# A change to a kernel

A Trainium2 kernel in raw Bass for eight cores. Each change is traced through the code before it is run; then its result is given, and at the end why.

## The inputs

From the reference program:

~~~python
D_MODEL = 2048
BATCH = 1
SEQ = 256
DEPTH = 1
CHUNK = 64
N_META = 16
MIX_DIM = D_MODEL
MLA_HEADS = 8
D_NOPE = 128
D_ROPE = 64
D_QK = D_NOPE + D_ROPE
D_V = 128
Q_RANK = 384
KV_RANK = 512
ROPE_THETA = 10000.0
ATTN_DIM = MLA_HEADS * D_V
Q_BLOCK = 128
CONV_DIM = MIX_DIM - ATTN_DIM
CONV_WIDTH = 3
IN_DIM = Q_RANK + KV_RANK + D_ROPE + 3 * CONV_DIM
PEER_HEADS = 8
N_KEYS = 128
N_EXPERTS = N_KEYS * N_KEYS
D_KEY = 256
D_HALF = D_KEY // 2
PEER_TOPK = 16
PEER_BLOCK = 128
DEEPNORM_ALPHA = (2.0 * DEPTH) ** 0.25
DEEPNORM_BETA = (8.0 * DEPTH) ** -0.25
EPS = 1e-5
NEG_INF = -1e30
kernel_name = "hybrid_mla_shortconv_peer_deepnorm"
_drawn_inputs = setup_inputs
def setup_inputs(seed: int = 0) -> dict:
    key = jax.random.key(seed)
    ks = jax.random.split(key, 24)
    f32 = jnp.float32
    def nrm(k, shape, scale):
        return jax.random.normal(k, shape, f32) * scale
    def gain(k, shape):
        return 1.0 + 0.02 * jax.random.normal(k, shape, f32)
    return {
        "x": nrm(ks[0], (BATCH, SEQ, D_MODEL), 1.0),
        "meta_tokens": nrm(ks[1], (N_META, D_MODEL), 1.0),
        "ln0_g": gain(ks[2], (D_MODEL,)),
        "ln0_b": nrm(ks[3], (D_MODEL,), 0.02),
        "w_in": nrm(ks[4], (DEPTH, D_MODEL, IN_DIM), D_MODEL ** -0.5),
        "q_norm_g": gain(ks[5], (DEPTH, Q_RANK)),
        "kv_norm_g": gain(ks[6], (DEPTH, KV_RANK)),
        "w_uq": nrm(ks[7], (DEPTH, Q_RANK, MLA_HEADS * D_QK), Q_RANK ** -0.5),
        "w_ukv": nrm(ks[8], (DEPTH, KV_RANK, MLA_HEADS * (D_NOPE + D_V)), KV_RANK ** -0.5),
        "conv_w": nrm(ks[9], (DEPTH, CONV_WIDTH, CONV_DIM), CONV_WIDTH ** -0.5),
        "attn_out_g": gain(ks[10], (DEPTH, ATTN_DIM)),
        "conv_out_g": gain(ks[11], (DEPTH, CONV_DIM)),
        "w_o": nrm(ks[12], (DEPTH, MIX_DIM, D_MODEL), MIX_DIM ** -0.5 * DEEPNORM_BETA),
        "ln1_g": gain(ks[13], (DEPTH, D_MODEL)),
        "ln1_b": nrm(ks[14], (DEPTH, D_MODEL), 0.02),
        "peer_w_query": nrm(ks[15], (DEPTH, D_MODEL, PEER_HEADS * D_KEY), D_MODEL ** -0.5),
        "peer_sub_keys": nrm(ks[16], (DEPTH, 2, N_KEYS, D_HALF), D_HALF ** -0.5),
        "peer_u": nrm(ks[17], (DEPTH, N_EXPERTS, D_MODEL), D_MODEL ** -0.5),
        "peer_v": nrm(ks[18], (DEPTH, N_EXPERTS, D_MODEL), DEEPNORM_BETA),
        "ln2_g": gain(ks[19], (DEPTH, D_MODEL)),
        "ln2_b": nrm(ks[20], (DEPTH, D_MODEL), 0.02),
    }
def setup_inputs(seed=0):
    import zlib
    import numpy as np
    out = dict(_drawn_inputs(seed))
    spreads = {}
    factors = {}
    for name, (base, spread) in spreads.items():
        noise = np.random.default_rng([zlib.crc32(name.encode()), seed]).standard_normal(out[name].shape)
        drawn = base * np.exp(spread * noise) if base else spread * noise
        out[name] = __import__('jax').numpy.asarray(drawn.astype(out[name].dtype))
    for name, factor in factors.items():
        out[name] = (out[name] * factor).astype(out[name].dtype)
    return out
~~~

## The kernel

This version passes the check below. Parts that the changes do not touch are left out, as marked.

~~~python
from contextlib import ExitStack
import numpy as np
import concourse.bass as bass
from concourse import mybir
ALU = mybir.AluOpType
ACT = mybir.ActivationFunctionType
AX = mybir.AxisListType
F32 = mybir.dt.float32
U32 = mybir.dt.uint32
P = 128
CORES = 8
D = 2048
KT = D // P
SEQ, META = 256, 16
L = META + SEQ
T = SEQ // CORES
J = P // T
W = D // J
PREV = 2
HEADS, D_NOPE, D_ROPE, D_V = 8, 128, 64, 128
HALF = D_ROPE // 2
D_QK = D_NOPE + D_ROPE
Q_RANK, KV_RANK = 384, 512
QT, KVT = Q_RANK // P, KV_RANK // P
HPG = HEADS // J
CONV_DIM = 1024
CT = CONV_DIM // P
CONV_W = 3
CHUNK = 64
OFF_KR = Q_RANK + KV_RANK
OFF_B = OFF_KR + D_ROPE
OFF_C = OFF_B + CONV_DIM
OFF_H = OFF_C + CONV_DIM
PEER_HEADS, N_KEYS, D_HALF, TOPK = 8, 128, 128, 16
BATCHES = PEER_HEADS // J
TILES = BATCHES * TOPK
ALPHA = 2.0 ** 0.25
EPS = 1e-5
SCALE = float(D_QK) ** -0.5
NEG = -2.0 ** 100
THETA = 10000.0
KEY_TILES = [(0, P), (P, P), (2 * P, META)]
KV_W = KV_RANK + D_ROPE + Q_RANK
RING = 15
PAIRS = RING // 2
BN = 6
QUARTER_W = W // 4
MOST_W = W - QUARTER_W
WARM_MATMULS = 6
class Columns:
    def __init__(self, *fields):
        self.at, self.width = {}, 0
        for name, n in fields:
            self.at[name] = (self.width, n)
            self.width += n
    def cut(self, array, name, parts=P):
        lo, n = self.at[name]
        return array[0:parts, lo:lo + n]
EARLY = Columns(("ident", P), ("same_token", P), ("block_mask", J), ("ln0_gT", KT), ("ln0_bT", KT),
                ("conv_w", CT * CONV_W), ("conv_g", CT))
ROWS = Columns(("ln0_g", W), ("ln0_b", W), ("kv_g", KV_RANK), ("q_g", Q_RANK), ("attn_g", HPG * D_V), ("mask", L),
               ("ln1_g", W), ("ln1_b", W), ("ln2_g", W), ("ln2_b", W))
MIDDLE = Columns(("key_cos", 3 * HALF), ("key_sin", 3 * HALF), ("q_cos", HALF), ("q_sin", HALF),
                 ("iota", TOPK), ("sub_keys", 2 * N_KEYS))
SPREADS = [(lo, min(512, ROWS.width - lo)) for lo in range(0, ROWS.width, 512)]
ROW_PARTS = J * len(SPREADS)
def order_of_tokens(core):
    own = META + core * T
    first = list(range(own - PREV, own + T))
    return first + [p for p in list(range(META, L)) + list(range(META)) if p not in first]
def constants(core):
# ... lines 72 to 74 left out
    def tables(positions):
        ang = positions.astype(np.float32)[:, None] * inv[None, :]
        return np.cos(ang), np.sin(ang)
# ... lines 78 to 81 left out
    chunk = np.where(pos < META, 0, (pos - META) // CHUNK + 1)
    mask = np.where(chunk <= core * T // CHUNK + 1, 0.0, NEG)
    return {
        "ident": np.eye(P), "same_token": p[:, None] % T == p[None, :] % T,
        "block_mask": p[:, None] // T == np.arange(J)[None, :],
        "mask": np.broadcast_to(mask, (J, L)), "key_cos": key_cos.reshape(P, -1), "key_sin": key_sin.reshape(P, -1),
        "q_cos": q_cos, "q_sin": q_sin, "iota": np.broadcast_to(np.arange(TOPK), (P, TOPK)),
    }
X_ORDER = (2, 0, 1)
STREAM = ([("x", t) for t in X_ORDER]
# ... lines 92 to 94 left out
N_LOADS = len(STREAM)
LATE = (TILES - 2, TILES - 1)
PLACE = {item: n for n, item in enumerate(STREAM)}
def build(nc, x_all, early_in, rows_in, middle_in, weights, peer_uv, out):
    ctx = ExitStack()
    def sb(name, shape, dt=F32):
        return ctx.enter_context(nc.sbuf_tensor(name, shape, dt))
    def sem(name):
        return ctx.enter_context(nc.semaphore(name))
    with ctx:
        ring = sb("ring", [P, RING, D])
        early, middle = sb("early", [P, EARLY.width]), sb("middle", [P, MIDDLE.width])
        rows_sb = sb("rows_sb", [P, ROWS.width])
        hT = sb("hT", [P, KT * L])
        own_h = sb("own_h", [P, W])
        stats, own_stats = sb("stats", [P, 3, J * BN]), sb("own_stats", [P, 2 * BN])
        spread_stats = sb("spread_stats", [P, J * 2 * BN])
        mv = sb("mv", [P, 4, 2])
        std, rstd = sb("std", [P, 4]), sb("rstd", [P, 1])
        ln0_scale = sb("ln0_scale", [P, 3, 2])
        ones, eps = sb("ones", [P, P]), sb("eps", [P, 1])
        y, tap = sb("y", [P, CT, T]), sb("tap", [P, CT, T])
        square = sb("square", [P, KV_RANK])
        mean_sq = sb("mean_sq", [P, 8])
        rms = sb("rms", [P, 8])
        ckv = sb("ckv", [P, 3, KV_RANK])
        krot, rope_a = sb("krot", [P, 3, D_ROPE]), sb("rope_a", [P, D_ROPE])
        cqn, cqT = sb("cqn", [T, Q_RANK]), sb("cqT", [P, QT, T])
        ckvT, krT = sb("ckvT", [P, KVT * L]), sb("krT", [D_ROPE, L])
        qn, qrot, qrope_a = sb("qn", [P, HPG, D_NOPE]), sb("qrot", [P, HPG, D_ROPE]), sb("qrope_a", [P, HPG, D_ROPE])
        qnT, qrT = sb("qnT", [P, HPG, P]), sb("qrT", [D_ROPE, HPG, P])
        qp, qpT = sb("qp", [P, HPG * KV_RANK]), sb("qpT", [P, KVT * HPG * P])
# ... lines 127 to 129 left out
        on, mixA = sb("on", [P, HPG, D_V]), sb("mixA", [P, HPG, P])
# ... lines 131 to 140 left out
        def reuse(buffer, *shapes):
            lo = 0
            for shape in shapes:
                n, names = int(np.prod(shape)), "abc"[:len(shape)]
                yield buffer[:, lo:lo + n].rearrange(f"p ({' '.join(names)}) -> p {' '.join(names)}",
                                                     **dict(zip(names, shape)))
                lo += n
            assert lo <= buffer.shape[1]
        resid, h1, h1_alpha, spread, mixing, sc, sc2, pqT, cand = reuse(
            hT, (W,), (W,), (W,), (J, P), (TILES, T), (2, N_KEYS), (2, N_KEYS), (2, P), (TOPK * TOPK,))
# ... lines 151 to 163 left out
        psum = ctx.enter_context(nc.psum_tensor("psum", [P, 8 * 512], F32))
        ps = [psum[:, b * 512:(b + 1) * 512] for b in range(8)]
        h1_rows = psum[:, 4 * 512:8 * 512]
        out_rows = psum[:, QUARTER_W:QUARTER_W + W]
        out_most, out_rest = out_rows[:, 0:MOST_W], out_rows[:, MOST_W:W]
        ident, same_token = EARLY.cut(early, "ident"), EARLY.cut(early, "same_token")
        landed = [sem(f"landed{s}") for s in range(RING)]
        gathered = [sem(f"gathered{s}") for s in range(PAIRS)]
        late_u_landed = [sem(f"late_u{g}_landed") for g in LATE]
        next_to_last_v_landed, last_v_landed = sem("next_to_last_v_landed"), [sem(f"last_v{h}_landed") for h in range(3)]
        early_loaded, rows_loaded, middle_loaded = sem("early_loaded"), sem("rows_loaded"), sem("middle_loaded")
        blocks_made, rows_spread, rows_copied = sem("blocks_made"), sem("rows_spread"), sem("rows_copied")
        used = {kind: sem(f"{kind}_used") for kind in ("ch", "kvq", "uq", "b", "uk", "uv", "wo", "pq", "u", "v")}
        vec_step = sem("vec_step")
        eps_set, var_ready, rooted = sem("eps_set"), sem("var_ready"), sem("rooted")
        ln0_scaled, x_normed_act, x_normed_dve = sem("ln0_scaled"), sem("x_normed_act"), sem("x_normed_dve")
        own_picked, own_ready = sem("own_picked"), sem("own_ready")
        stats_spread, stats_folded = sem("stats_spread"), sem("stats_folded")
        h_turned, hT_even, hT_odd = sem("h_turned"), sem("hT_even"), sem("hT_odd")
        c_copied, u_ready, u_turned, conv_done = sem("c_copied"), sem("u_ready"), sem("u_turned"), sem("conv_done")
        kv_done, q_parted, meta_parted = sem("kv_done"), sem("q_parted"), sem("meta_parted")
        folded, squared = sem("folded"), sem("squared")
        cq_ready, cq_turned, cqT_ready = sem("cq_ready"), sem("cq_turned"), sem("cqT_ready")
        ckv_ready, krot_ready, k_turned = sem("ckv_ready"), sem("krot_ready"), sem("k_turned")
        kT_act, kT_dve = sem("kT_act"), sem("kT_dve")
        qn_ready, qr_ready, q_turned, qnT_ready, qrT_ready = (sem("qn_ready"), sem("qr_ready"), sem("q_turned"),
                                                              sem("qnT_ready"), sem("qrT_ready"))
        qp_act, qp_dve, qp_turned = sem("qp_act"), sem("qp_dve"), sem("qp_turned")
        qpT_act, qpT_dve = sem("qpT_act"), sem("qpT_dve")
        scored, shifted, exped, p_ready = sem("scored"), sem("shifted"), sem("exped"), sem("p_ready")
        p_turned, pT_copied, pTm_copied = sem("p_turned"), sem("pT_copied"), sem("pTm_copied")
        av_done, av_act, av_dve = sem("av_done"), sem("av_act"), sem("av_dve")
        o_squared, o_summed, o_normed, o_turned, mixA_ready = (sem("o_squared"), sem("o_summed"), sem("o_normed"),
# ... lines 197 to 199 left out
        spread_ready = sem("spread_ready")
        h1_ready, h1_turned, h1T_act, h1T_dve, h1_spread = (sem("h1_ready"), sem("h1_turned"), sem("h1T_act"),
                                                            sem("h1T_dve"), sem("h1_spread"))
        pq_copied, pq_turned, pqT_copied, keyed, sc_copied = (sem("pq_copied"), sem("pq_turned"), sem("pqT_copied"),
# ... lines 204 to 207 left out
        most_done = sem("most_done")
        out_ready, stored = sem("out_ready"), sem("stored")
        def pair(g):
            lo = 2 * (g % PAIRS)
            return ring[:, lo:lo + 2, :].rearrange("p s n -> p (s n)")
        def slot(kind, k, width=D):
            if kind in ("u", "v"):
                return pair(k)[:, 0:D] if kind == "u" else pair(k)[:, D:2 * D]
            return ring[:, PLACE[kind, k] % RING, 0:width]
        def wait_landed(eng, kind, k):
            n = PLACE[kind, k]
            eng.wait_ge(landed[n % RING], 16 * (n // RING + 1))
        def wait_gathered(eng, g):
            eng.wait_ge(gathered[g % PAIRS], 16 * (g // PAIRS + 1))
        def wait_slot_free(eng, n):
            if n >= RING:
                kind, k = STREAM[n - RING]
                if kind == "x":
                    eng.wait_ge(hT_odd, KT // 2)
                else:
                    eng.wait_ge(used[kind], k + 1)
        def wait_pair_free(eng, g):
            if g >= PAIRS:
                eng.wait_ge(used["v"], g - PAIRS + 1)
            else:
                latest = max(n for n in range(N_LOADS) if n % RING in (2 * g, 2 * g + 1))
                kind, k = STREAM[latest]
                eng.wait_ge(used[kind], k + 1)
        spread_banks = (0, 1, 2, 4, 5, 6, 7, 0, 1)
        assert len(spread_banks) == len(SPREADS)
        def ch_part(k, which, g):
            return slot("ch", k).rearrange("p (w g n) -> p w g n", w=2, g=2)[:, which, g]
        def kvq_part(k, lo, n):
            return slot("kvq", k // 2, 2 * KV_W).rearrange("p (k n) -> p k n", k=2)[:, k % 2, lo:lo + n]
        block = ctx.enter_context(nc.Block())
        @block.sync
        def _(sp):
            for n in range(N_LOADS):
                kind, k = STREAM[n]
                wait_slot_free(sp, n)
                if kind == "x":
                    lo, rows_n = KEY_TILES[k]
                    sp.dma_start(ring[0:rows_n, n % RING, :], x_all[lo:lo + rows_n, :]).then_inc(landed[n % RING], 16)
                    if k == X_ORDER[-1]:
                        sp.dma_start(middle[:, :], middle_in[:, :]).then_inc(middle_loaded, 16)
                else:
                    src = weights[kind][k]
                    sp.dma_start(ring[:, n % RING, 0:src.shape[1]], src).then_inc(landed[n % RING], 16)
            sp.wait_ge(out_ready, 1)
            sp.dma_start(out[:, 0:W // 2], resid[:, 0:W // 2]).then_inc(stored, 16)
            sp.wait_ge(stored, 2 * 16)
        @block.gpsimd
        def _(pool):
            pool.wait_ge(early_loaded, 16)
            nc.gpsimd.tensor_copy(row_blocks[:, 0:ROW_PARTS * T].rearrange("p (c t) -> p c t", t=T),
                                  ident[0:ROW_PARTS, 0:ROW_PARTS].unsqueeze(2).to_broadcast([ROW_PARTS, ROW_PARTS, T])
                                  ).then_inc(blocks_made, 1)
            def gather(o, table, index, done):
                pool.indirect_dma_start(o, None, table, bass.IndirectOffsetOnAxis(ap=index, axis=0)).then_inc(done, 16)
            for g in range(LATE[0]):
                if g % TOPK == 0:
                    pool.wait_ge(rows_ready, g // TOPK + 1)
                wait_pair_free(pool, g)
                gather(pair(g), peer_uv[:, :], rows[:, g:g + 1], gathered[g % PAIRS])
            half_rows = peer_uv.rearrange("e (h n) -> (e h) n", h=2)
            quarter_rows = peer_uv.rearrange("e (h n) -> (e h) n", h=4)
            eighth_rows = peer_uv.rearrange("e (h n) -> (e h) n", h=8)
            for i, g in enumerate(LATE):
                wait_pair_free(pool, g)
                gather(slot("u", g), half_rows, late_rows[:, i:i + 1], late_u_landed[i])
            gather(slot("v", LATE[0]), half_rows, late_rows[:, 2:3], next_to_last_v_landed)
            gather(slot("v", LATE[1])[:, 0:D // 2], quarter_rows, late_rows[:, 3:4], last_v_landed[0])
            for h in range(2):
                lo = (2 + h) * D // 4
                gather(slot("v", LATE[1])[:, lo:lo + D // 4], eighth_rows, late_rows[:, 4 + h:5 + h], last_v_landed[1 + h])
        @block.tensor
        def _(pe):
            mm = nc.tensor.matmul
            def rows_of(j, n=T):
                return slice(j * n, (j + 1) * n)
            def fold_stats(bank, count, width):
                pe.wait_ge(stats_spread, count)
                mm(ps[bank][:, 0:width], same_token, spread_stats[:, 0:width], start=True, stop=True
                   ).then_inc(stats_folded, 1)
            def spread_rows(n):
                lo, w = SPREADS[n]
                if spread_banks[n] in spread_banks[:n]:
                    pe.wait_ge(rows_copied, spread_banks.index(spread_banks[n]) + 1)
                mm(ps[spread_banks[n]][:, 0:w], row_blocks[:, n * P:(n + 1) * P], row_chunks[:, 0:w],
                   start=True, stop=True).then_inc(rows_spread, 1)
            pe.wait_ge(early_loaded, 16)
            pe.wait_ge(rows_loaded, 16)
            pe.wait_ge(blocks_made, 1)
            for n in range(len(SPREADS)):
                spread_rows(n)
            pe.wait_ge(x_normed_act, 1)
            for j in range(J):
                last = mm(ps[3][rows_of(j), :], ident[:, PREV:PREV + T], slot("x", 0)[:, j * W:(j + 1) * W],
                          start=True, stop=True)
            last.then_inc(own_picked, 1)
            pe.wait_ge(x_normed_dve, 2)
# ... lines 309 to 316 left out
            def conv_inputs(k):
                pe.wait_ge(hT_even if k % 2 == 0 else hT_odd, k // 2 + 1)
                wait_landed(pe, "ch", k)
                for which in range(2):
                    for g in range(2):
                        last = mm(ps[which][rows_of(g, 64), :], hT[:, k, 0:64], ch_part(k, which, g),
                                  start=k == 0, stop=k == KT - 1)
                last.then_inc(used["ch"], 1)
            def latent(k):
                wait_landed(pe, "kvq", k // 2)
                for t in range(2):
                    mm(ps[4 + t][:, :], hT[:, k, t * P:(t + 1) * P], kvq_part(k, 0, KV_RANK),
                       start=k == 0, stop=k == KT - 1)
                    last = mm(ps[2][:, t * D_ROPE:(t + 1) * D_ROPE], hT[:, k, t * P:(t + 1) * P],
                              kvq_part(k, KV_RANK, D_ROPE), start=k == 0 and t == 0, stop=k == KT - 1 and t == 1)
                if k == KT - 1:
                    last.then_inc(kv_done, 1)
# ... lines 334 to 356 left out
            def gate_b(i):
                wait_landed(pe, "b", i)
                if i == 0:
                    pe.wait_ge(c_copied, 1)
                w = slot("b", i).rearrange("p (k j n) -> p k j n", k=2, j=J)
                for kk in range(2):
                    k = 2 * i + kk
                    for j in range(J):
                        last = mm(ps[0][rows_of(j), 0:CONV_DIM // J], hT[:, k, PREV:PREV + T], w[:, kk, j],
                                  start=k == 0, stop=k == KT - 1)
                last.then_inc(used["b"], 1)
# ... lines 368 to 371 left out
            pe.wait_ge(u_ready, 1)
            mm(ps[1][0:META, 0:D_ROPE], fold_meta, q_part[:, Q_RANK:], start=True, stop=True).then_inc(folded, 1)
            pe.wait_ge(meta_parted, 1)
            mm(ps[6][0:META, :], fold_meta, meta_part, start=True, stop=True).then_inc(folded, 1)
            pe.wait_ge(own_ready, 1)
            for m in range(4):
# ... lines 378 to 436 left out
            for i in range(HPG):
                for m in range(KVT):
                    mm(ps[2 + i][:, 0:L], qpT[:, m, i * P:(i + 1) * P], ckvT[:, m, :], start=m == 0, stop=False)
                mm(ps[2 + i][:, 0:L], qrT[:, i, :], krT[:, :], start=False, stop=True).then_inc(scored, 1)
            pe.wait_ge(b_copied, 1)
            for i in range(2):
# ... lines 443 to 465 left out
            def project(n):
                wait_landed(pe, "wo", n)
                for j in range(J):
                    if n < CT:
                        stat = mixC[:, n, :]
                    else:
                        h = n - CT
                        stat = mixA[:, h % HPG, (h // HPG) * T:(h // HPG + 1) * T]
                    last = mm(ps[1][rows_of(j), :], stat, slot("wo", n)[:, j * W:(j + 1) * W],
                              start=False, stop=n == KT - 1)
                last.then_inc(used["wo"], 1)
            pe.wait_ge(av_act, 1)
            pe.wait_ge(av_dve, 1)
            for i in range(HPG):
                for m in range(KVT):
# ... lines 481 to 483 left out
                    for j in range(J):
                        last = mm(ps[2][rows_of(j), i * D_V:(i + 1) * D_V],
                                  avT[:, m, i * P + j * T:i * P + (j + 1) * T], w[:, HPG * j + i],
                                  start=m == 0, stop=m == KVT - 1)
                    if i == HPG - 1 and m % 2 == 1:
                        last.then_inc(used["uv"], 1)
            mm(ps[1][:, :], ident, own_h[:, :], start=True, stop=False)
            pe.wait_ge(mixC_ready, 1)
            project(0)
            project(1)
            pe.wait_ge(o_squared, 1)
            mm(ps[3][:, 0:1], same_token, mean_sq[:, 4:5], start=True, stop=True).then_inc(o_summed, 1)
            project(2)
            project(3)
            pe.wait_ge(o_normed, 1)
            for i in range(HPG):
                last = nc.tensor.transpose(ps[3][:, P + i * P:P + (i + 1) * P], on[:, i, :], ident)
            last.then_inc(o_turned, 1)
            for n in range(4, CT):
                project(n)
            pe.wait_ge(mixA_ready, 1)
            for n in range(CT, KT):
                project(n)
            fold_stats(3, 1, J * BN)
            pe.wait_ge(h1_ready, 1)
            for m in range(J):
                last = nc.tensor.transpose(ps[2 + m // 2][:, (m % 2) * P:(m % 2 + 1) * P], h1[:, m * P:(m + 1) * P],
                                           ident)
            last.then_inc(h1_turned, 1)
            def query(n):
                wait_landed(pe, "pq", n)
                batch, i = n // (KT // 2), n % (KT // 2)
                w = slot("pq", n).rearrange("p (k j n) -> p k j n", k=2, j=J)
                for kk in range(2):
                    k = 2 * i + kk
                    for j in range(J):
                        last = mm(ps[batch][rows_of(j), 0:2 * D_HALF], h1T[:, k % J, (k // J) * T:(k // J + 1) * T],
                                  w[:, kk, j], start=k == 0, stop=k == KT - 1)
                last.then_inc(used["pq"], 1)
            def turn_query(batch):
                pe.wait_ge(pq_copied, batch + 1)
                if batch:
                    pe.wait_ge(sc_copied, batch)
                for c in range(2):
                    last = nc.tensor.transpose(ps[3][:, c * P:(c + 1) * P], pq[:, c * D_HALF:(c + 1) * D_HALF], ident)
                last.then_inc(pq_turned, 1)
            def score_keys(batch):
                pe.wait_ge(pqT_copied, batch + 1)
                sub = MIDDLE.cut(middle, "sub_keys")
                for c in range(2):
                    last = mm(ps[3][:, (2 + c) * P:(3 + c) * P], pqT[:, c, :], sub[:, c * N_KEYS:(c + 1) * N_KEYS],
                              start=True, stop=True)
                last.then_inc(keyed, 1)
            pe.wait_ge(h1T_act, 1)
# ... lines 538 to 550 left out
            score_keys(1)
            mm(out_most, ident, h1_alpha[:, 0:MOST_W], start=True, stop=False)
            mm(out_rest, ident, h1_alpha[:, MOST_W:W], start=True, stop=False)
            def v_part(g, j, lo, n):
                return slot("v", g).rearrange("p (q j n) -> p j q n", q=4, j=J)[:, j, lo:lo + n]
            for g in range(TILES - 1):
# ... lines 557 to 561 left out
                for j in range(J):
                    mm(out_most[rows_of(j), :], mixing[:, g, :], v_part(g, j, 0, 3), start=False, stop=False)
                for j in range(J):
                    last = mm(out_rest[rows_of(j), :], mixing[:, g, :], v_part(g, j, 3, 1), start=False, stop=False)
                last.then_inc(used["v"], 1)
                if g == LATE[0] - 1:
                    for n in range(WARM_MATMULS):
                        mm(ps[2][:, 0:W // 2], ident, h1_alpha[:, 0:W // 2], start=True, stop=True)
            g = TILES - 1
            pe.wait_ge(mixing_ready, g + 1)
            pe.wait_ge(last_v_landed[0], 16)
            for j in range(J):
                mm(out_most[rows_of(j), 0:W // 2], mixing[:, g, :], v_part(g, j, 0, 2), start=False, stop=False)
            pe.wait_ge(last_v_landed[1], 16)
            for j in range(J):
                last = mm(out_most[rows_of(j), W // 2:], mixing[:, g, :], v_part(g, j, 2, 1), start=False, stop=True)
            last.then_inc(most_done, 1)
            pe.wait_ge(last_v_landed[2], 16)
            for j in range(J):
                last = mm(out_rest[rows_of(j), :], mixing[:, g, :], v_part(g, j, 3, 1), start=False, stop=True)
            last.then_inc(used["v"], 1)
            fold_stats(3, 2, J * 2 * BN)
        @block.scalar
        def _(act):
            act.dma_start(early[:, :], early_in[:, :]).then_inc(early_loaded, 16)
            act.dma_start(row_chunks[:, :], rows_in[:, :]).then_inc(rows_loaded, 16)
            def copy_rows(n):
                lo, w = SPREADS[n]
                act.wait_ge(rows_spread, n + 1)
                nc.scalar.copy(rows_sb[:, lo:lo + w], ps[spread_banks[n]][:, 0:w]).then_inc(rows_copied, 1)
            def root(o, mean_square, scale=1.0):
                nc.scalar.activation(o, mean_square, ACT.Sqrt, scale=scale, bias=eps[0:o.shape[0], :]
                                     ).then_inc(rooted, 1)
            def deviation(norm, col, parts=P):
                act.wait_ge(var_ready, norm)
                root(std[0:parts, col:col + 1], mv[0:parts, col, 1:2])
            act.wait_ge(eps_set, 1)
            for n, (t, copies) in enumerate(zip(X_ORDER, (range(0, 5), range(5, 7), range(7, 9)))):
                deviation(n + 1, t, KEY_TILES[t][1])
                if t == 0:
                    act.wait_ge(ln0_scaled, 1)
                    nc.scalar.activation(slot("x", 0), slot("x", 0), ACT.Identity, scale=ln0_scale[:, 0, 0:1],
                                         bias=ln0_scale[:, 0, 1:2]).then_inc(x_normed_act, 1)
                for c in copies:
                    copy_rows(c)
            act.wait_ge(early_loaded, 16)
            g0, b0 = EARLY.cut(early, "ln0_gT"), EARLY.cut(early, "ln0_bT")
            for k in range(0, KT, 2):
                act.wait_ge(h_turned, k + 1)
                nc.scalar.activation(hT[:, k, :], ps[4 + k % 4][:, 0:L], ACT.Identity, scale=g0[:, k:k + 1],
                                     bias=b0[:, k:k + 1]).then_inc(hT_even, 1)
            def mean_square(src, dim, col, done, parts=P):
                nc.scalar.activation(square[0:parts, 0:src.shape[-1]], src, ACT.Square, scale=float(dim) ** -0.5,
                                     accum_out=mean_sq[0:parts, col:col + 1]).then_inc(done, 1)
            act.wait_ge(used["kvq"], KT // 2)
            nc.scalar.copy(q_part, ps[7][:, 0:Q_RANK + D_ROPE]).then_inc(q_parted, 1)
# ... lines 618 to 661 left out
            def queries(batch):
                act.wait_ge(used["pq"], (batch + 1) * KT // 2)
                if batch:
                    act.wait_ge(pq_turned, batch)
                nc.scalar.copy(pq[:, :], ps[batch][:, 0:2 * D_HALF]).then_inc(pq_copied, 1)
                act.wait_ge(pq_turned, batch + 1)
                if batch:
                    act.wait_ge(keyed, batch)
                nc.scalar.copy(pqT, ps[3][:, 0:2 * P].rearrange("p (c n) -> p c n", c=2)
                               ).then_inc(pqT_copied, 1)
            def softmax_gate(batch):
                act.wait_ge(best_shifted, batch + 1)
                nc.scalar.activation(gate[:, :], best[:, :], ACT.Exp, bias=gsum[:, 0:1], scale=1.0,
                                     accum_out=gsum[:, 1:2]).then_inc(gate_exped, 1)
# ... lines 676 to 687 left out
            deviation(5, 3)
            act.wait_ge(out_ready, 2)
            act.dma_start(out[:, W // 2:], resid[:, W // 2:]).then_inc(stored, 16)
        @block.vector
        def _(dve):
            steps = [0]
            def step(ins):
                steps[0] += 1
                ins.then_inc(vec_step, 1)
            def settle():
                dve.wait_ge(vec_step, steps[0])
            def link(ins):
                step(ins)
                settle()
            roots = [0]
            def rooted_next():
                roots[0] += 1
                dve.wait_ge(rooted, roots[0])
            def spread_own(width):
                mask = EARLY.cut(early, "block_mask")
                shape = [P, J, width]
                nc.vector.tensor_tensor(spread_stats[:, 0:J * width].rearrange("p (j s) -> p j s", j=J),
                                        own_stats[:, 0:width].unsqueeze(1).to_broadcast(shape),
                                        mask.unsqueeze(2).to_broadcast(shape), ALU.mult).then_inc(stats_spread, 1)
            def block_norm(o, src, g, b, bank, count, done, width, pieces=1):
                dve.wait_ge(stats_folded, count)
                nc.vector.bn_aggr(mv[:, 3, :], ps[bank][:, 0:J * width]).then_inc(var_ready, 1)
                dve.wait_ge(var_ready, 3 + count)
                cuts = [slice(n * W // pieces, (n + 1) * W // pieces) for n in range(pieces)]
                step(nc.vector.scalar_tensor_tensor(out=resid, in0=src, scalar=mv[:, 3, 0:1], in1=g,
                                                    op0=ALU.subtract, op1=ALU.mult))
                rooted_next()
                link(nc.vector.reciprocal(rstd[:, :], std[:, 3:4]))
                for cut in cuts:
                    nc.vector.scalar_tensor_tensor(out=o[:, cut], in0=resid[:, cut], scalar=rstd[:, 0:1], in1=b[:, cut],
                                                   op0=ALU.mult, op1=ALU.add).then_inc(done, 1)
            def row_stats(t):
                n = KEY_TILES[t][1]
                wait_landed(dve, "x", t)
                for c in range(J):
                    step(nc.vector.bn_stats(stats[0:n, t, c * BN:(c + 1) * BN],
                                            slot("x", t)[0:n, c * 512:(c + 1) * 512]))
                settle()
                nc.vector.bn_aggr(mv[0:n, t, :], stats[0:n, t, :]).then_inc(var_ready, 1)
            def row_scale(t):
                n = KEY_TILES[t][1]
                rooted_next()
                link(nc.vector.reciprocal(ln0_scale[0:n, t, 0:1], std[0:n, t:t + 1]))
                if t == 0:
                    nc.vector.tensor_scalar(ln0_scale[:, t, 1:2], mv[:, t, 0:1], ln0_scale[:, t, 0:1], -1.0,
                                            ALU.mult, ALU.mult).then_inc(ln0_scaled, 1)
                else:
                    nc.vector.tensor_scalar(slot("x", t)[0:n], slot("x", t)[0:n], mv[0:n, t, 0:1],
                                            ln0_scale[0:n, t, 0:1], ALU.subtract, ALU.mult).then_inc(x_normed_dve, 1)
            nc.vector.memset(eps[:, :], EPS).then_inc(eps_set, 1)
            nc.vector.memset(ones[:, :], 1.0)
# ... lines 744 to 749 left out
            dve.wait_ge(early_loaded, 16)
            g0, b0 = EARLY.cut(early, "ln0_gT"), EARLY.cut(early, "ln0_bT")
            for k in range(1, KT, 2):
                dve.wait_ge(h_turned, k + 1)
                nc.vector.tensor_scalar(hT[:, k, :], ps[4 + k % 4][:, 0:L], g0[:, k:k + 1], b0[:, k:k + 1],
                                        ALU.mult, ALU.add).then_inc(hT_odd, 1)
            dve.wait_ge(own_picked, 1)
            dve.wait_ge(rows_copied, len(SPREADS))
# ... lines 758 to 760 left out
            def convolve():
# ... lines 762 to 765 left out
                for w in range(CONV_W):
# ... lines 767 to 774 left out
                    if w:
                        link(nc.vector.tensor_tensor(y[:, :, :], y[:, :, :], tap[:, :, :], ALU.add))
            def rotate(o, other, src, cos, sin, done):
                lo, hi = slice(0, HALF), slice(HALF, D_ROPE)
                for half, other_half in ((lo, hi), (hi, lo)):
                    step(nc.vector.tensor_tensor(o[..., half], src[..., half], cos, ALU.mult))
                    step(nc.vector.tensor_tensor(other[..., half], src[..., other_half], sin, ALU.mult))
                settle()
                nc.vector.tensor_tensor(o[..., lo], o[..., lo], other[..., lo], ALU.subtract).then_inc(done, 1)
                nc.vector.tensor_tensor(o[..., hi], o[..., hi], other[..., hi], ALU.add).then_inc(done, 1)
            def rotate_keys(t, raw):
                n = KEY_TILES[t][1]
                if t:
                    dve.wait_ge(krot_ready, 2 * t)
                cos, sin = (MIDDLE.cut(middle, name, n)[:, t * HALF:(t + 1) * HALF] for name in ("key_cos", "key_sin"))
                rotate(krot[0:n, t, :], rope_a[0:n, :], raw, cos, sin, krot_ready)
            def rms_norm(o, src, col, gain, done, parts=P):
                rooted_next()
                link(nc.vector.reciprocal(rms[0:parts, col:col + 1], rms[0:parts, col:col + 1]))
                nc.vector.scalar_tensor_tensor(out=o, in0=src, scalar=rms[0:parts, col:col + 1], in1=gain,
                                               op0=ALU.mult, op1=ALU.mult).then_inc(done, 1)
            dve.wait_ge(middle_loaded, 16)
            dve.wait_ge(used["kvq"], KT // 2)
# ... lines 798 to 830 left out
                link(nc.vector.tensor_tensor(prob[:, i, :], ps[2 + i][:, 0:L], ROWS.cut(rows_sb, "mask"), ALU.add))
# ... lines 832 to 839 left out
            bT = ps[0][:, 0:2 * P].rearrange("p (i j t) -> p j i t", i=2, j=J)
            link(nc.vector.tensor_tensor(oc[:, :, :].rearrange("p (j i) t -> p j i t", i=2), bT,
                                         y[:, :, :].rearrange("p (j i) t -> p j i t", i=2), ALU.mult))
            nc.vector.tensor_tensor(tap[:, :, :], oc[:, :, :], oc[:, :, :], ALU.mult).then_inc(oc_squared, 1)
            dve.wait_ge(p_turned, 1)
            nc.vector.tensor_copy(pTm[:, :], ps[5][0:META, 0:HPG * P]).then_inc(pTm_copied, 1)
            rooted_next()
            link(nc.vector.reciprocal(conv_rms[:, :], conv_rms[:, :]))
            link(nc.vector.tensor_tensor(oc[:, :, :], oc[:, :, :],
                                         conv_rms[:, :].unsqueeze(1).to_broadcast([P, CT, T]), ALU.mult))
            nc.vector.tensor_tensor(mixC[:, :, :], oc[:, :, :],
                                    EARLY.cut(early, "conv_g").unsqueeze(2).to_broadcast([P, CT, T]), ALU.mult
                                    ).then_inc(mixC_ready, 1)
            dve.wait_ge(av_done, 2)
            nc.vector.tensor_copy(avT[:, 2:4, :], ps[7][:, :].rearrange("p (m n) -> p m n", m=2)).then_inc(av_dve, 1)
            rooted_next()
            link(nc.vector.reciprocal(rms[:, 4:5], rms[:, 4:5]))
            attn_g = ROWS.cut(rows_sb, "attn_g").rearrange("p (i n) -> p i n", i=HPG)
            nc.vector.scalar_tensor_tensor(out=on[:, :, :], in0=ps[2][:, 0:HPG * D_V].rearrange("p (i n) -> p i n", i=HPG),
                                           scalar=rms[:, 4:5], in1=attn_g, op0=ALU.mult, op1=ALU.mult
                                           ).then_inc(o_normed, 1)
            dve.wait_ge(o_turned, 1)
            nc.vector.tensor_copy(mixA[:, :, :], ps[3][:, P:P + HPG * P].rearrange("p (i n) -> p i n", i=HPG)
                                  ).then_inc(mixA_ready, 1)
            dve.wait_ge(used["wo"], KT)
            link(nc.vector.bn_stats(own_stats[:, 0:BN], ps[1][:, :]))
            spread_own(BN)
            block_norm(h1, ps[1][:, :], ROWS.cut(rows_sb, "ln1_g"), ROWS.cut(rows_sb, "ln1_b"), 3, 1, h1_ready, BN)
            dve.wait_ge(h1_ready, 1)
            nc.vector.tensor_tensor(spread, same_token.unsqueeze(1).to_broadcast([P, J, P]),
                                    EARLY.cut(early, "block_mask").unsqueeze(2).to_broadcast([P, J, P]), ALU.mult)
            nc.vector.tensor_scalar(h1_alpha, h1, ALPHA, None, ALU.mult).then_inc(spread_ready, 1)
            dve.wait_ge(h1_turned, 1)
            nc.vector.tensor_copy(h1T[:, 2:4, :], ps[3][:, 0:2 * P].rearrange("p (m n) -> p m n", m=2)
                                  ).then_inc(h1T_dve, 1)
            def top16(values, indices, src, spare):
                link(nc.vector.max(values[:, 0:8], src))
                step(nc.vector.max_index(indices[:, 0:8], values[:, 0:8], src))
                link(nc.vector.match_replace(spare, values[:, 0:8], src, -3.0e38))
                link(nc.vector.max(values[:, 8:16], spare))
                step(nc.vector.max_index(indices[:, 8:16], values[:, 8:16], spare))
            def pick(batch):
                dve.wait_ge(keyed, batch + 1)
# ... lines 883 to 885 left out
                for c in range(2):
                    top16(tv[:, c, :], ti[:, c, :], sc[:, c, :], sc2[:, c, :])
                settle()
                grid = [P, TOPK, TOPK]
                step(nc.vector.tensor_copy(tif[:, :, :], ti[:, :, :]))
                link(nc.vector.tensor_tensor(cand.rearrange("p (a b) -> p a b", a=TOPK),
                                             tv[:, 0, :].unsqueeze(2).to_broadcast(grid),
                                             tv[:, 1, :].unsqueeze(1).to_broadcast(grid), ALU.add))
                if batch:
                    dve.wait_ge(gated, batch)
# ... lines 896 to 913 left out
                if batch == BATCHES - 1:
                    step(nc.vector.tensor_scalar(late_rows[:, 0:2], row_f[:, TOPK - 2:TOPK], 2.0, None, ALU.mult))
                    step(nc.vector.tensor_scalar(late_rows[:, 2:3], row_f[:, TOPK - 2:TOPK - 1], 2.0, 1.0,
                                                 ALU.mult, ALU.add))
                    step(nc.vector.tensor_scalar(late_rows[:, 3:4], row_f[:, TOPK - 1:TOPK], 4.0, 2.0,
                                                 ALU.mult, ALU.add))
                    for h in range(2):
                        step(nc.vector.tensor_scalar(late_rows[:, 4 + h:5 + h], row_f[:, TOPK - 1:TOPK],
                                                     8.0, float(6 + h), ALU.mult, ALU.add))
                    settle()
                nc.vector.tensor_copy(rows[:, batch * TOPK:(batch + 1) * TOPK], row_f[:, :]).then_inc(rows_ready, 1)
                dve.wait_ge(gate_exped, batch + 1)
                link(nc.vector.reciprocal(gsum[:, 2:3], gsum[:, 1:2]))
                link(nc.vector.tensor_scalar(gate[:, :], gate[:, :], gsum[:, 2:3], None, ALU.mult))
                shape = [P, TOPK, T]
                nc.vector.tensor_tensor(mixing[:, batch * TOPK:(batch + 1) * TOPK, :],
                                        same_token[:, 0:T].unsqueeze(1).to_broadcast(shape),
                                        gate[:, :].unsqueeze(2).to_broadcast(shape), ALU.mult).then_inc(gated, 1)
            pick(0)
            pick(1)
            dve.wait_ge(h1_spread, 1)
            for g in range(TILES):
                if g in LATE:
                    dve.wait_ge(late_u_landed[g - LATE[0]], 16)
                else:
                    wait_gathered(dve, g)
                nc.vector.scalar_tensor_tensor(out=slot("u", g), in0=slot("u", g), scalar=1.0, in1=h1_rows,
                                               op0=ALU.mult, op1=ALU.mult, accum_out=dot[:, g:g + 1]
                                               ).then_inc(used["u"], 1)
            dve.wait_ge(most_done, 1)
            step(nc.vector.bn_stats(own_stats[:, 0:BN], out_most))
            dve.wait_ge(used["v"], TILES)
            link(nc.vector.bn_stats(own_stats[:, BN:2 * BN], out_rest))
            spread_own(2 * BN)
            block_norm(resid, out_rows, ROWS.cut(rows_sb, "ln2_g"), ROWS.cut(rows_sb, "ln2_b"), 3, 2, out_ready, 2 * BN,
                       pieces=2)
def kernel(**inputs):
    import concourse.bacc as bacc
    from concourse.bass_utils import run_bass_kernel_spmd
    a = {name: np.asarray(v) for name, v in inputs.items()}
    w_in, w_uq, w_ukv, w_o, w_pq = (a[n][0] for n in ("w_in", "w_uq", "w_ukv", "w_o", "peer_w_query"))
    def joined(table, names, parts):
        return np.ascontiguousarray(np.concatenate([np.asarray(table[n], np.float32).reshape(parts, -1)
                                                    for n in names], axis=1))
    def everywhere(v):
        return np.broadcast_to(v, (J, v.size))
    def row_chunks(rows):
        padded = np.zeros((J, len(SPREADS), 512), np.float32)
        for c, (lo, w) in enumerate(SPREADS):
            padded[:, c, 0:w] = rows[:, lo:lo + w]
        return np.ascontiguousarray(padded.transpose(1, 0, 2).reshape(ROW_PARTS, 512))
    def k_pairs(w):
        return w.reshape(KT // 2, 2, P, -1).transpose(0, 2, 1, 3).reshape(KT // 2, P, -1)
    kv_cols = np.concatenate([w_in[:, Q_RANK:OFF_KR], w_in[:, OFF_KR:OFF_B], w_in[:, 0:Q_RANK]], axis=1)
    heads = w_ukv.reshape(KV_RANK, HEADS, D_NOPE + D_V)
    uk = heads[:, :, :D_NOPE].transpose(2, 1, 0).reshape(P, 2, -1).transpose(1, 0, 2)
    uv = heads[:, :, D_NOPE:].reshape(2, 2, P, HEADS * D_V).transpose(0, 2, 1, 3).reshape(2, P, -1)
    weights = {
        "ch": w_in[:, OFF_C:].reshape(KT, P, -1), "kvq": k_pairs(kv_cols), "uq": w_uq.reshape(QT, P, -1),
        "b": k_pairs(w_in[:, OFF_B:OFF_C]), "uk": uk, "uv": uv,
        "wo": np.concatenate([w_o[HEADS * D_V:], w_o[:HEADS * D_V]]).reshape(KT, P, -1),
        "pq": np.concatenate([k_pairs(w_pq[:, b * D // 2:(b + 1) * D // 2]) for b in range(BATCHES)]),
    }
    params = {
        "ln0_gT": a["ln0_g"].reshape(KT, P).T, "ln0_bT": a["ln0_b"].reshape(KT, P).T,
        "conv_w": a["conv_w"][0].reshape(CONV_W * CT, P).T, "conv_g": a["conv_out_g"][0].reshape(CT, P).T,
        "kv_g": everywhere(a["kv_norm_g"][0]), "q_g": everywhere(a["q_norm_g"][0]), "attn_g": a["attn_out_g"][0],
        "sub_keys": a["peer_sub_keys"][0].transpose(2, 0, 1), "ln0_g": a["ln0_g"], "ln0_b": a["ln0_b"],
        "ln1_g": a["ln1_g"][0], "ln1_b": a["ln1_b"][0], "ln2_g": a["ln2_g"][0], "ln2_b": a["ln2_b"][0],
    }
    shared = {f"w_{n}": np.ascontiguousarray(w) for n, w in weights.items()}
    quarters_first = a["peer_v"][0].reshape(-1, J, 4, QUARTER_W).transpose(0, 2, 1, 3).reshape(-1, D)
    shared.update(peer_uv=np.concatenate([a["peer_u"][0], quarters_first], axis=1))
    positions = np.concatenate([a["meta_tokens"], a["x"][0]], axis=0)
    maps = []
    for core in range(CORES):
        known = {**constants(core), **params}
        maps.append({
            "x_all": np.ascontiguousarray(positions[order_of_tokens(core)]),
            "early": joined(known, EARLY.at, P), "middle": joined(known, MIDDLE.at, P),
            "rows": row_chunks(joined(known, ROWS.at, J)),
            **shared,
        })
    nc = bacc.Bacc("TRN2", target_bir_lowering=False, num_devices=CORES)
    ap = {n: nc.dram_tensor(f"in_{n}", v.shape, F32, kind="ExternalInput").ap() for n, v in maps[0].items()}
    out = nc.dram_tensor("out", (P, W), F32, kind="ExternalOutput").ap()
    build(nc, ap["x_all"], ap["early"], ap["rows"], ap["middle"],
          {n: ap[f"w_{n}"] for n in weights}, ap["peer_uv"], out)
    maps = [{f"in_{n}": v for n, v in m.items()} for m in maps]
    results = run_bass_kernel_spmd(nc, maps, core_ids=list(range(CORES))).results
    parts = [np.asarray(r["out"]).reshape(J, T, W).transpose(1, 0, 2).reshape(T, D) for r in results]
    return np.concatenate(parts, axis=0)[None]
~~~

## The check

Each version is built for the chip and then run in the instruction-level simulator with its race detector on. The run must end, and the outputs must be finite and agree with the reference within bounds. A version can fail by a data race, a semaphore race, a deadlock, NaN or inf, wrong values, a read of memory that it has not written, or a refusal by the build. The simulator fills memory that was never written with NaN and refuses most reads of bytes that still belong to an earlier tile.

## Change 1, to the kernel above

~~~diff
--- before.py
+++ after.py
@@ -108,7 +108,6 @@
         hT = sb("hT", [P, KT * L])
         own_h = sb("own_h", [P, W])
         stats, own_stats = sb("stats", [P, 3, J * BN]), sb("own_stats", [P, 2 * BN])
-        spread_stats = sb("spread_stats", [P, J * 2 * BN])
         mv = sb("mv", [P, 4, 2])
         std, rstd = sb("std", [P, 4]), sb("rstd", [P, 1])
         ln0_scale = sb("ln0_scale", [P, 3, 2])
@@ -178,7 +177,7 @@
         eps_set, var_ready, rooted = sem("eps_set"), sem("var_ready"), sem("rooted")
         ln0_scaled, x_normed_act, x_normed_dve = sem("ln0_scaled"), sem("x_normed_act"), sem("x_normed_dve")
         own_picked, own_ready = sem("own_picked"), sem("own_ready")
-        stats_spread, stats_folded = sem("stats_spread"), sem("stats_folded")
+        stats_made, stats_folded = sem("stats_made"), sem("stats_folded")
         h_turned, hT_even, hT_odd = sem("h_turned"), sem("hT_even"), sem("hT_odd")
         c_copied, u_ready, u_turned, conv_done = sem("c_copied"), sem("u_ready"), sem("u_turned"), sem("conv_done")
         kv_done, q_parted, meta_parted = sem("kv_done"), sem("q_parted"), sem("meta_parted")
@@ -285,10 +284,12 @@
             mm = nc.tensor.matmul
             def rows_of(j, n=T):
                 return slice(j * n, (j + 1) * n)
-            def fold_stats(bank, count, width):
-                pe.wait_ge(stats_spread, count)
-                mm(ps[bank][:, 0:width], same_token, spread_stats[:, 0:width], start=True, stop=True
-                   ).then_inc(stats_folded, 1)
+            def fold_stats(count, part):
+                pe.wait_ge(stats_made, count)
+                for j in range(J):
+                    last = mm(ps[4 + j][:, part * BN:(part + 1) * BN], same_token[rows_of(j), :],
+                              own_stats[rows_of(j), part * BN:(part + 1) * BN], start=True, stop=True)
+                last.then_inc(stats_folded, 1)
             def spread_rows(n):
                 lo, w = SPREADS[n]
                 if spread_banks[n] in spread_banks[:n]:
@@ -504,7 +505,7 @@
             pe.wait_ge(mixA_ready, 1)
             for n in range(CT, KT):
                 project(n)
-            fold_stats(3, 1, J * BN)
+            fold_stats(1, 0)
             pe.wait_ge(h1_ready, 1)
             for m in range(J):
                 last = nc.tensor.transpose(ps[2 + m // 2][:, (m % 2) * P:(m % 2 + 1) * P], h1[:, m * P:(m + 1) * P],
@@ -576,11 +577,12 @@
             for j in range(J):
                 last = mm(out_most[rows_of(j), W // 2:], mixing[:, g, :], v_part(g, j, 2, 1), start=False, stop=True)
             last.then_inc(most_done, 1)
+            fold_stats(2, 0)
             pe.wait_ge(last_v_landed[2], 16)
             for j in range(J):
                 last = mm(out_rest[rows_of(j), :], mixing[:, g, :], v_part(g, j, 3, 1), start=False, stop=True)
             last.then_inc(used["v"], 1)
-            fold_stats(3, 2, J * 2 * BN)
+            fold_stats(3, 1)
         @block.scalar
         def _(act):
             act.dma_start(early[:, :], early_in[:, :]).then_inc(early_loaded, 16)
@@ -703,24 +705,10 @@
             def rooted_next():
                 roots[0] += 1
                 dve.wait_ge(rooted, roots[0])
-            def spread_own(width):
-                mask = EARLY.cut(early, "block_mask")
-                shape = [P, J, width]
-                nc.vector.tensor_tensor(spread_stats[:, 0:J * width].rearrange("p (j s) -> p j s", j=J),
-                                        own_stats[:, 0:width].unsqueeze(1).to_broadcast(shape),
-                                        mask.unsqueeze(2).to_broadcast(shape), ALU.mult).then_inc(stats_spread, 1)
-            def block_norm(o, src, g, b, bank, count, done, width, pieces=1):
+            def block_variance(count, parts):
                 dve.wait_ge(stats_folded, count)
-                nc.vector.bn_aggr(mv[:, 3, :], ps[bank][:, 0:J * width]).then_inc(var_ready, 1)
-                dve.wait_ge(var_ready, 3 + count)
-                cuts = [slice(n * W // pieces, (n + 1) * W // pieces) for n in range(pieces)]
-                step(nc.vector.scalar_tensor_tensor(out=resid, in0=src, scalar=mv[:, 3, 0:1], in1=g,
-                                                    op0=ALU.subtract, op1=ALU.mult))
-                rooted_next()
-                link(nc.vector.reciprocal(rstd[:, :], std[:, 3:4]))
-                for cut in cuts:
-                    nc.vector.scalar_tensor_tensor(out=o[:, cut], in0=resid[:, cut], scalar=rstd[:, 0:1], in1=b[:, cut],
-                                                   op0=ALU.mult, op1=ALU.add).then_inc(done, 1)
+                folded_stats = psum[:, 4 * 512:8 * 512].rearrange("p (j n) -> p j n", j=J)[:, :, 0:parts * BN]
+                nc.vector.bn_aggr(mv[:, 3, :], folded_stats).then_inc(var_ready, 1)
             def row_stats(t):
                 n = KEY_TILES[t][1]
                 wait_landed(dve, "x", t)
@@ -862,9 +850,15 @@
             nc.vector.tensor_copy(mixA[:, :, :], ps[3][:, P:P + HPG * P].rearrange("p (i n) -> p i n", i=HPG)
                                   ).then_inc(mixA_ready, 1)
             dve.wait_ge(used["wo"], KT)
-            link(nc.vector.bn_stats(own_stats[:, 0:BN], ps[1][:, :]))
-            spread_own(BN)
-            block_norm(h1, ps[1][:, :], ROWS.cut(rows_sb, "ln1_g"), ROWS.cut(rows_sb, "ln1_b"), 3, 1, h1_ready, BN)
+            nc.vector.bn_stats(own_stats[:, 0:BN], ps[1][:, :]).then_inc(stats_made, 1)
+            block_variance(1, 1)
+            dve.wait_ge(var_ready, 4)
+            step(nc.vector.scalar_tensor_tensor(out=resid, in0=ps[1][:, :], scalar=mv[:, 3, 0:1],
+                                                in1=ROWS.cut(rows_sb, "ln1_g"), op0=ALU.subtract, op1=ALU.mult))
+            rooted_next()
+            link(nc.vector.reciprocal(rstd[:, :], std[:, 3:4]))
+            nc.vector.scalar_tensor_tensor(out=h1, in0=resid, scalar=rstd[:, 0:1], in1=ROWS.cut(rows_sb, "ln1_b"),
+                                           op0=ALU.mult, op1=ALU.add).then_inc(h1_ready, 1)
             dve.wait_ge(h1_ready, 1)
             nc.vector.tensor_tensor(spread, same_token.unsqueeze(1).to_broadcast([P, J, P]),
                                     EARLY.cut(early, "block_mask").unsqueeze(2).to_broadcast([P, J, P]), ALU.mult)
@@ -940,13 +934,23 @@
                 nc.vector.scalar_tensor_tensor(out=slot("u", g), in0=slot("u", g), scalar=1.0, in1=h1_rows,
                                                op0=ALU.mult, op1=ALU.mult, accum_out=dot[:, g:g + 1]
                                                ).then_inc(used["u"], 1)
+            gain, bias = ROWS.cut(rows_sb, "ln2_g"), ROWS.cut(rows_sb, "ln2_b")
             dve.wait_ge(most_done, 1)
-            step(nc.vector.bn_stats(own_stats[:, 0:BN], out_most))
+            nc.vector.bn_stats(own_stats[:, 0:BN], out_most).then_inc(stats_made, 1)
+            step(nc.vector.tensor_tensor(resid[:, 0:MOST_W], out_most, gain[:, 0:MOST_W], ALU.mult))
             dve.wait_ge(used["v"], TILES)
-            link(nc.vector.bn_stats(own_stats[:, BN:2 * BN], out_rest))
-            spread_own(2 * BN)
-            block_norm(resid, out_rows, ROWS.cut(rows_sb, "ln2_g"), ROWS.cut(rows_sb, "ln2_b"), 3, 2, out_ready, 2 * BN,
-                       pieces=2)
+            nc.vector.bn_stats(own_stats[:, BN:2 * BN], out_rest).then_inc(stats_made, 1)
+            step(nc.vector.tensor_tensor(resid[:, MOST_W:W], out_rest, gain[:, MOST_W:W], ALU.mult))
+            block_variance(3, 2)
+            dve.wait_ge(var_ready, 5)
+            settle()
+            step(nc.vector.scalar_tensor_tensor(out=resid, in0=gain, scalar=mv[:, 3, 0:1], in1=resid,
+                                                op0=ALU.mult, op1=ALU.subtract, reverse1=True))
+            rooted_next()
+            link(nc.vector.reciprocal(rstd[:, :], std[:, 3:4]))
+            for cut in (slice(0, W // 2), slice(W // 2, W)):
+                nc.vector.scalar_tensor_tensor(out=resid[:, cut], in0=resid[:, cut], scalar=rstd[:, 0:1],
+                                               in1=bias[:, cut], op0=ALU.mult, op1=ALU.add).then_inc(out_ready, 1)
 def kernel(**inputs):
     import concourse.bacc as bacc
     from concourse.bass_utils import run_bass_kernel_spmd
~~~

### Trace

1. Hunks in order.
- The SBUF tensor `spread_stats` `[P, 48]` goes.
- Semaphore `stats_spread` becomes `stats_made`.
- PE `fold_stats(count, part)` becomes four matmuls with K = 32, into `ps[4 + j]`, columns `part*6:part*6+6`.
- The call after the `wo` projections becomes `fold_stats(1, 0)`.
- `fold_stats(2, 0)` is added after `most_done`, and the final call becomes `fold_stats(3, 1)`.
- DVE `spread_own` and `block_norm` go; `block_variance(count, parts)` aggregates a strided view over banks 4 to 7.
- The first norm is written inline with `ps[1]`, `resid`, `h1`.
- The last norm multiplies by the gain before the mean is known, using `resid`, `gain`, `mv`, and `reverse1=True`.

2. Is the fold arithmetically the same? Formerly the mask put `own_stats` of block j in column group j, and a contraction over 128 partitions with `same_token` gave out[m, j, s] = own_stats[32j + m%32, s]. Now for j = 0, rows 0:32 of `same_token` select k with k%32 == m%32, so bank 4 holds own_stats[m%32, s]. For j = 3, rows 96:128 give own_stats[96 + m%32, s] in bank 7. These are the same numbers, with every output partition 0 to 127 written.

3. Are the operands legal? Stationary `same_token[rows_of(j), :]` is [32, 128] and moving `own_stats[rows_of(j), ...]` is [32, 6]. Both start at partition 32j, one of 0/32/64/96, and the output starts at partition 0. The Trainium skill's tensor engine page allows row tiles at those starts. The PSUM page warns that two TensorE writes from different row tiles must not share a bank at once; here row tile j alone goes to bank 4 + j, so four tiles meet four banks. In the third fold row tile j returns to the same bank. The preceding full-height matmuls write `out_rest` (columns 512:640, bank 1) and `out_most` (128:512, bank 0), not 4 to 7.

4. Who last touched banks 4 to 7 before fold 1? PE has passed `pe.wait_ge(av_act, 1)`, `pe.wait_ge(av_dve, 1)`, `mixC_ready`, `o_normed` and `mixA_ready`. The DVE copies of `ps[5]` and `ps[7]` precede `mixA_ready` on the DVE queue. Fold 1 also waits `stats_made` 1, later still on DVE. The ACT side reads of the AV banks end with `av_act`. No printed reader is left over.

5. After fold 1, can the spreading of h1 into `h1_rows` (banks 4 to 7) overwrite statistics still being read? `bn_aggr` increments `var_ready`; DVE waits 4, then forms `h1` and increments `h1_ready`. PE executes `pe.wait_ge(h1_ready, 1)` before anything following. The read is finished first.

6. Does fold 2 overwrite `h1_rows` while DVE dots still read it? The last reader is g = 31 of the `scalar_tensor_tensor` loop. DVE then waits `most_done` and issues `bn_stats` with `stats_made` reaching 2; fold 2 waits 2. DVE is a strict FIFO, so the dots come first. In addition PE waits `mixing_ready` 32 before the last tile, and those weights depend on the last dot. Ordered twice.

7. Cycle question. PE increments `most_done` before waiting `stats_made` 2. DVE needs only `most_done`, and earlier the gathers, to supply it. It then waits `used["v"]` = 32, which PE reaches after fold 2 and `last_v_landed[2]`. PE next waits `stats_made` 3, raised after that DVE wait. DVE waits `stats_folded` 3, raised last. Each wait is met by an earlier step of the other queue, so there is no cycle.

8. Counts. `stats_made`: 1, 2, 3, all by DVE. `stats_folded`: 1, 2, 3, all by PE on the last of four matmuls; the tensor engine page says matmuls complete in program order even across row tiles, so one increment covers the four. `var_ready` is 3 from the row statistics, then 4 and 5, matching `deviation(5, 3)`. No increments compete.

9. Does the third fold's `start=True` spoil part 0? It writes columns 6:12 of banks 4 to 7 and clears the written bits of each whole bank. The PSUM page says only bits are cleared and the data stay readable by VectorE. Nothing accumulates on columns 0:6 afterwards, so fold 2's values remain for `bn_aggr`.

10. `own_stats` hazards. The `most_done` `bn_stats` overwrites columns 0:6, last read by fold 1, whose `stats_folded` 1 DVE awaited. The next `bn_stats` writes columns 6:12 and fold 2 reads 0:6; the bytes are disjoint. Fold 3 reads 6:12 after `stats_made` 3.

11. Bank conflicts in the tail. After `most_done` PE writes banks 4 to 7 and bank 1, while DVE reads `out_most` in bank 0. After `used["v"]` 32, DVE reads bank 1 while fold 3 writes banks 4 to 7. `bn_aggr` reads banks 4 to 7 only at `stats_folded` 3, when PE has nothing left. No pair shares a bank.

12. Is the new `bn_aggr` input sensible? View `[P, 4, 6]`, later `[P, 4, 12]`, step 512 words within a partition, with dim 0 the partitions. The groups of six come in the old order: block, then part. The Trainium skill's advanced details page permits one instruction to read several banks, and `h1_rows` likewise spans four. All 48 words per partition are written by folds 2 and 3 before the read; for fold 1, all 24.

13. The removed `link` calls. The old link ordered `bn_stats` against `spread_own` on DVE; that reader is now PE, which waits `stats_made`. In the first norm, `var_ready` 4 guards `mv`, and the `link` on the reciprocal settles the stepped `resid` write and `rstd` before `h1`. Closed.

14. The last norm. `resid[:, 0:384] = out_most*gain`, and `resid[:, 384:512] = out_rest*gain`; each has one PSUM input and one SBUF input. `settle()` precedes the in-place instruction, and `var_ready` 5 guards the mean. With op1 reversed it gives resid − gain*mean, which equals gain*(out − mean). Without reversal the sign would flip; `reverse1=True` states the reversal, though the skill does not describe that argument. Then `rooted_next`, the reciprocal with settle, multiply by rstd and add bias: the same formula as before.

15. The stores. `out_ready` 1 covers columns 0:256, 2 covers 256:512, as SP and ACT await. The intermediate writes of `resid` all precede the first increment. `resid` was last read by the h1 instruction, awaited through `h1_ready`. No bytes move while being stored.

16. Leftover names: no printed line still uses `spread_stats`, `stats_spread`, `spread_own` or `block_norm`; `block_mask` still serves `spread`. The partly omitted routines have no evident part in these names.

17. Weighing: no fault is established. The riskiest new access is fold 2 writing over `h1_rows` in banks 4 to 7, closed by `pe.wait_ge(stats_made, count)` with count 2, behind all dots on DVE. What remains uncertain is the builder's acceptance and meaning of `reverse1` and the strided `bn_aggr` view. The forecast is a pass.

Verdict before the run: it passes the check (chance of passing: 87 in 100).

### Result

The version passed the check. It also gave the right result on a Trainium2 chip.

## Why change 1 passed

A near version failed with a data race:

~~~text
PsumBankConflict: PSUM bank conflict (core 0): PE WRITE(psum) and the earlier PE WRITE(psum) both use PSUM bank 3, partitions 0-31, and nothing orders them: the earlier instruction is PE instruction #497 and engine PE is only synchronized with PE instructions through #496. PSUM collision: two Tensor Engine matmuls from different row tiles (stationary operands at SBUF partitions 0 and 32, tiling mode 32x128) write the same PSUM bank quadrant (partitions 0-127 and 0-127) without ordering. The PE array runs different row tiles of one tiling mode concurrently; on trn2 this is NRT error 1004 (PSUM_COLLISION) at 4 or more fp32 columns per matmul and silently wrong sums at 1-2 columns.
[cut]
~~~

From that version to this one:

~~~diff
--- before.py
+++ after.py
@@ -288,5 +288,5 @@
                 pe.wait_ge(stats_made, count)
                 for j in range(J):
-                    last = mm(ps[3][:, (part * J + j) * BN:(part * J + j + 1) * BN], same_token[rows_of(j), :],
+                    last = mm(ps[4 + j][:, part * BN:(part + 1) * BN], same_token[rows_of(j), :],
                               own_stats[rows_of(j), part * BN:(part + 1) * BN], start=True, stop=True)
                 last.then_inc(stats_folded, 1)
@@ -708,5 +708,6 @@
             def block_variance(count, parts):
                 dve.wait_ge(stats_folded, count)
-                nc.vector.bn_aggr(mv[:, 3, :], ps[3][:, 0:parts * J * BN]).then_inc(var_ready, 1)
+                folded_stats = psum[:, 4 * 512:8 * 512].rearrange("p (j n) -> p j n", j=J)[:, :, 0:parts * BN]
+                nc.vector.bn_aggr(mv[:, 3, :], folded_stats).then_inc(var_ready, 1)
             def row_stats(t):
                 n = KEY_TILES[t][1]
~~~

The easiest place to break is `fold_stats`. It now issues four K = 32 matmuls whose stationary rows start at partitions 0, 32, 64 and 96, so they are four row tiles, and no wait stands between them. The line that keeps this right is `mm(ps[4 + j][:, part * BN:(part + 1) * BN], ...)`: tile j owns bank 4 + j, and a later fold returns each tile to its own bank.

The near version wrote `ps[3][:, (part * J + j) * BN:...]`, putting all four tiles in bank 3 at disjoint columns. The message reports row tiles at partitions 0 and 32 writing bank 3 unordered, likely j = 0 and j = 1 of the first fold, which it does not name. Disjoint columns do not help. The rule, in the message and in the Trainium skill's PSUM page, is that different row tiles must not write one bank quadrant at the same time. Each matmul writes six fp32 columns, within the message's error 1004 case. The near version on a chip: not run.

Before the change each fold was a single 128-row matmul over statistics that the Vector engine had spread with the block mask, so the fold had no separate row tiles. Reusing banks 4 to 7 is safe because `h1_rows` is last read by the dots, ahead of the `bn_stats` that raises `stats_made` to 2 on the Vector queue. `block_variance` reads the four banks only after `stats_folded`.

The trace in hindsight. The forecast was right. Step 3 decided it: row tile j alone goes to bank 4 + j, under the PSUM page's row-tile rule. Step 6's second reason, that the weights behind `mixing_ready` depend on the last dot, rests on left-out lines; its first reason, the Vector queue order with `stats_made` 2, suffices. Step 4's account of earlier bank readers is partly on left-out lines. The pass settles the doubts of step 17: the builder accepts the strided `bn_aggr` view and `reverse1=True`, and both give the right values, on the chip as well.

To carry over. When one matmul is split into K = 32 matmuls whose operands start at different partitions, check that each row tile writes its own PSUM bank; disjoint columns of one bank are not enough without ordering between them.
